# A change to a kernel

A Trainium2 kernel in raw Bass. Each change is traced through the code before it is run; then its result is given, and at the end why.

## The inputs

From the reference program:

~~~python
D_MODEL = 1024
BATCH = 1
SEQ = 256
DEPTH = 2
EXPAND = 2
D_INNER = EXPAND * D_MODEL
N_MEM = 256
EPS = 1e-6
NEG = -1e30
BIG = 1e30
POOL_WINDOWS = (2, 4, 8, 16)
POOL_WIDTH = 3 * D_INNER // 8
POOL_GROUP = POOL_WIDTH // len(POOL_WINDOWS)
RET_HEADS = 4
RET_DK = 128
RET_DV = 192
RET_CHUNK = 128
ROPE_BASE = 10000.0
MEM_HEADS = 4
MEM_DH = 128
MEM_WIDTH = MEM_HEADS * MEM_DH
NSA_HEADS = 12
NSA_KV = 2
NSA_HPG = NSA_HEADS // NSA_KV
NSA_DH = 128
CMP_BLOCK = 32
CMP_STRIDE = 16
CMP_HIDDEN = 256
SLC_BLOCK = 64
SLC_TOPK = 8
WINDOW = 512
NSA_QBLOCK = 32
REL_BUCKETS = 32
REL_MAX_DIST = 128
EVEN_SPLITS = (POOL_WIDTH, RET_HEADS * RET_DK, RET_HEADS * RET_DK, RET_HEADS * RET_DV, MEM_WIDTH, D_INNER)
ODD_SPLITS = (NSA_HEADS * NSA_DH,) + (NSA_KV * NSA_DH,) * 6 + (3 * NSA_HEADS, MEM_WIDTH, D_INNER)
EVEN_COLS = sum(EVEN_SPLITS)
ODD_COLS = sum(ODD_SPLITS)
GRID_W = 64
NA_HEADS = 8
NA_HEAD_DIM = 64
NA_WIN_ROWS = 8
NA_WIN_COLS = 16
MLA_HEADS = 8
MLA_Q_RANK = 384
def setup_inputs(seed=0):
    out = dict(first_inputs(seed))
    for name, value in second_inputs(seed + 1).items():
        if name != "x":
            out[name + "_2"] = value
    return out
def setup_inputs(seed=0):
    import zlib
    import numpy as np
    out = dict(_drawn_inputs(seed))
    spreads = {}
    factors = {'mem_norm_g': 8.0,
     'od_cmp_pe': 3.039,
     'od_cmp_b1': 8.0,
     'norm_mix_2': 7.392,
     'na_rpb_2': 6.171,
     'mla_q_norm_2': 8.0,
     'mla_kv_norm_2': 8.0,
     'norm_moe_2': 3.784,
     'norm_ple_2': 178.154,
     'norm_final_2': 181.211}
    for name, (base, spread) in spreads.items():
        noise = np.random.default_rng([zlib.crc32(name.encode()), seed]).standard_normal(out[name].shape)
        drawn = base * np.exp(spread * noise) if base else spread * noise
        out[name] = __import__('jax').numpy.asarray(drawn.astype(out[name].dtype))
    for name, factor in factors.items():
        out[name] = (out[name] * factor).astype(out[name].dtype)
    return out
~~~

## The kernel

This version passes the check below. Parts that the changes do not touch are left out, as marked.

~~~python
from contextlib import ExitStack
import numpy as np
import concourse.bass as bass
from concourse import mybir
ALU = mybir.AluOpType
ACT = mybir.ActivationFunctionType
F32 = mybir.dt.float32
AX = mybir.AxisListType.X
P = 128
T = 256
TT = T // P
D = 1024
KC = D // P
EPS = 1e-6
NEG = -1e30
RING = 12
SLOT = 2048
RH, RDK, RDV = 4, 128, 192
HALFV = RDV // 2
MH = 4
NH, NKV, HPG = 12, 2, 6
CB, CS, NCMP = 32, 16, 15
BUCKETS = 32
WIN = (2, 4, 8, 16)
PAD = 16
CPAD = 32
BIASW = 384
LAYERS = 2
NAH, NAD = 8, 64
NADR, NADC = 15, 31
GRIDW = 64
MLH, MLN, MLR, MLV = 8, 64, 32, 64
QR, KVR = 384, 256
NE, CAP = 16, 32
NBIAS = 5 * NADC + GRIDW
GC_MEM, GC_EVEN, GC_ODD, GC_POOL, GC_B1, GC_L = 0, 8, 16, 24, 32, 36
GL = 29
# ... lines 38 to 40 left out
    cols = [np.eye(P, dtype=np.float32)]
    at = {"ident": (0, P)}
    def put(name, a):
        a = np.asarray(a, np.float32).reshape(P, -1)
        at[name] = (sum(c.shape[1] for c in cols), a.shape[1])
        cols.append(a)
    tok = np.arange(T).reshape(TT, P).T
# ... lines 48 to 56 left out
    first = np.arange(PAD)
# ... lines 58 to 74 left out
    big = 16 + (np.log(np.maximum(n, 1).astype(np.float32) / 16) / np.log(128 / 16) * 16).astype(np.int32)
# ... lines 76 to 82 left out
    def __init__(self, eng, sem):
        self.eng, self.sem, self.base, self.n, self.saved = eng, sem, 0, 0, []
    def link(self, ins):
        self.n += 1
        ins.then_inc(self.sem, 1)
        self.eng.wait_ge(self.sem, self.base + self.n)
    def enter(self, i, stride):
        self.saved.append((self.base, self.n, stride))
        self.base, self.n = self.base + self.n + i * stride, 0
    def leave(self, trips):
        base, n, stride = self.saved.pop()
        assert self.n == stride, ("steps of a loop's body", self.n, stride)
        self.base, self.n = base, n + trips * stride
class Ring:
    def __init__(self):
        self.n, self.extra, self.saved = 0, 0, []
    def next(self):
        n = self.n
        self.n += 1
        return n % RING, n // RING + 1 + self.extra, n
# ... lines 103 to 107 left out
        start, extra, units = self.saved.pop()
# ... lines 109 to 112 left out
    take = lambda: [fill.pop(0)] if fill else []
# ... lines 114 to 121 left out
EVEN = ([("norm", 0), ("normT", 0), ("norm", 1), ("uT", 0)] + proj("e_mk", 0) + [("normT", 1)]
        + proj("e_mk", 1) + proj("e_mv", 0) + [("bias", 0), ("uT", 1)] + proj("e_xq", 0, 1) + proj("e_mv", 1)
        + attention(MH, proj("e_gate", 8, 9) + proj("e_rq", 0, 1) + proj("e_rk", 0))
        + proj("e_rk", 1) + proj("e_rv", 0) + [("qkT", i) for i in range(4)] + proj("e_rv", 1, 2)
        + proj("e_za", 0)
        + [("RS", 0)] + proj("e_gate", 4) + [("RS", 1), ("RO", 0)] + proj("e_gate", 5)
# ... lines 128 to 131 left out
ODD = ([("norm", 2)] + proj("o_mk", 0, 1) + [("normT", 2)] + proj("o_mv", 0) + [("uT", 2)] + proj("o_xq", 0, 1) + proj("o_mv", 1)
       + attention(MH, proj("o_gate", 6, 7) + proj("o_kc", 0) + proj("o_vc", 0) + proj("o_ks", 0))
       + proj("o_kw", 0) + [("cmp", 0)] + proj("o_vs", 0) + [("cmpT", 0)] + proj("o_vw", 0) + proj("o_gl", 0)
       + proj("o_q", 0) + [("cmpO", 0)]
       + [("NS", 0)] + proj("o_q", 1)
       + [e for h, f in enumerate([("o_gate", 0), ("o_q", 2), ("o_gate", 1), ("o_q", 3), ("o_gate", 2), ("o_q", 4),
# ... lines 138 to 144 left out
LAYER = (proj("naq", 0, 1) + proj("nak", 0, 1) + proj("nav", 0, 1)
         + [(e[0], e[1]) if e[0] != "proj" else e for e in _NA[:-1]] + [("latent", 0)] + proj("gb", 0) + _NA[-1:]
         + [("LN", 0)] + proj("wq", 0, 1, 2, 3) + proj("wkv", 0, 1, 2, 3, 4, 5) + [("QT", i) for i in range(4)]
         + [(e[0], e[1] + NAH) if e[0] != "proj" else e for e in _ML]
         + [("pT", 0)] + proj("yb", 0, 1, 2, 3) + [("out", 2)])
PLE_W = proj("pw", 0, 1, 2, 3)
PLE_G = proj("pg", 0, 1, 2, 3)
FIRST_TASKS = [e[1:] for e in EVEN + ODD if e[0] == "proj"]
LAYER_TASKS = [e[1:] for e in LAYER + PLE_W + PLE_G if e[0] == "proj"]
PBANKS = 3
# ... lines 155 to 160 left out
    before = len(range(b, len(FIRST_TASKS), PBANKS))
    per = len(range(b, len(LAYER_TASKS), PBANKS))
    return k, b, before + k // PBANKS + 1 + l * per
OUT_ROWS = {0: [(1536 + 256 * i, P) for i in range(2)] + [(768 + 192 * i, HALFV) for i in range(4)]
            + [(192 * i, HALFV) for i in range(4)],
# ... lines 166 to 172 stand in the diff
        n = SHARE.get(name, 1)
# ... lines 174 to 181 left out
FIRST_UNITS = [u for e in EVEN + ODD for u in units_of(e)]
# ... lines 183 to 197 stand in the diff
        rpb_rows = nc.dram_tensor("rpb_rows", [LAYERS, P, NAH, NBIAS], F32, kind="Internal").ap()
        top = [0]
        def take(words):
            top[0] += words
            assert top[0] <= WORDS, top[0]
            return top[0] - words
        def view(off, rows, *dims, start=0):
            n = int(np.prod(dims))
            v = big[start:start + rows, off:off + n]
            if len(dims) == 1:
                return v
            names = "abcd"[:len(dims)]
            return v.rearrange(f"p ({' '.join(names)}) -> p {' '.join(names)}",
                               **{c: d for c, d in zip(names, dims)})
        def strided(off, rows, *dims):
            return bass.AP(big, off, [[WORDS, rows]] + [list(d) for d in dims])
# ... lines 214 to 220 stand in the diff
            o, n = at[name]
# ... lines 222 to 225 left out
        gl = view(take(GL), P, GL)
# ... lines 227 to 234 left out
        G_at = take(20 * T)
        G = view(G_at, P, 20, T)
        memx = view(G_at, P, TT, D)
        memT_at = take(KC * T)
        memT = view(memT_at, P, KC, T)
# ... lines 240 to 245 left out
        xq_at = take(3072)
        e_xq, e_mk, e_mv = (view(xq_at + 1024 * i, P, *d) for i, d in enumerate([(4, T), (4, T), (TT, 512)]))
        pooled = view(xq_at, HALFV, 8, T)
        rr_at = take(2048)
        rr = view(rr_at, P, 2, TT, 512)
# ... lines 251 to 258 stand in the diff
        gnr = view(gst + 32, P, 2, TT)
        rot = view(u_at, P, 2, TT, 4, 64)
        top[0] = arena
# ... lines 262 to 268 stand in the diff
        sx_at = take(3072)
        S_W = 528
        kvc = view(sx_at, P, 2, NKV, T)
        X_at = sx_at + 2 * NKV * T
        Xc = view(X_at, P, 2, CB, CPAD)
# ... lines 274 to 283 stand in the diff
        top[0] = memT_at
        na_at = take(3072)
        naq, nak, nav = (view(na_at + 1024 * i, P, *d) for i, d in enumerate([(4, T), (4, T), (TT, 512)]))
# ... lines 287 to 290 left out
        F_at = take(NAH * NBIAS)
# ... lines 292 to 304 stand in the diff
        prep = view(na_at + 512, P, TT, 4, CAP)
# ... lines 306 to 313 left out
        pT = view(B_at + 1536, P, TT, T)
# ... lines 315 to 319 left out
        consts_in, mem_in, x_in, rows_in, table_in = (sem(n) for n in ("consts_in", "mem_in", "x_in", "rows_in", "table_in"))
        decay_in, biasrow_out, biasT_in, finalg_in, lastg_in = (
# ... lines 322 to 327 stand in the diff
        norm_ss, norm_rstd, u_ready = sem("norm_ss"), sem("norm_rstd"), sem("u_ready")
        uT_psum, uT_ready = sem("uT_psum"), sem("uT_ready")
        proj_done = sem("proj_done")
        evict = [sem(f"evicted{b}") for b in range(PBANKS)]
        tanh_ready = sem("tanh_ready")
        sc_done, negmax, exp_done, recip_done = sem("scores_done"), sem("negmax"), sem("exp_done"), sem("recip_done")
        probs_ready, pT_psum, pT_ready, pv_done, pv_read = (
            sem(n) for n in ("probs_ready", "pT_psum", "pT_ready", "pv_done", "pv_read"))
# ... lines 336 to 340 left out
        pooled_ready = sem("pooled")
# ... lines 342 to 370 left out
        def wait_evicted(eng, l, name, i):
            _, b, n = task_at(l, name, i)
            eng.wait_ge(evict[b], n)
        def bank_of(l, name, i):
# ... lines 375 to 380 stand in the diff
            return j if l is None else 4 + j + 3 * l
        def normT_at(l, j):
            return j if l is None else 3 + j + 3 * l
# ... lines 384 to 398 left out
        G_OF = {"e_gate": lambda i: (HALFV, 2 * i) if i < 8 else (P, 16 + 2 * (i - 8)),
# ... lines 400 to 403 left out
        def _(sp):
# ... lines 405 to 409 left out
            o_off = dict(o_q=0, o_kc=1536, o_vc=1792, o_ks=2048, o_vs=2304, o_kw=2560, o_vw=2816, o_gl=3072,
                         o_xq=3108, o_gate=3620)
            l_off = dict(naq=0, nak=512, nav=1024, ql=1536, kvl=1920, kr=2176, ga=2208, gb=3232)
            def slot_view(s, rows, *dims):
# ... lines 414 to 426 stand in the diff
                name, i = unit[0], unit[1]
# ... lines 428 to 450 left out
                if unit == ("o_kc", 0):
                    wait_done(sp, None, "o_mv", 1)
                    g = a["final_g"]
                    sp.dma_start(finalg, bass.AP(g.tensor, 0, [[0, P], [1, D]])).then_inc(finalg_in, 16)
            def flat(m, *lead):
# ... lines 456 to 480 stand in the diff
                        tall_l(a["w_out_2"], l, D, 0, D, OUT_ROWS[2][unit[2]][0], 256)
                with sp.Fori(0, NE) as e:
# ... lines 483 to 487 left out
                    for half in range(2):
                        for fb in range(2):
                            src = flat(a["moe_w2_2"])[bass.ds(le * D, D), half * 512:(half + 1) * 512]
# ... lines 491 to 497 stand in the diff
            sp.dma_start(lastg, bass.AP(g.tensor, 0, [[0, P], [1, D]])).then_inc(lastg_in, 16)
# ... lines 499 to 502 left out
        def _(pe):
# ... lines 504 to 519 stand in the diff
            def tr(dst, src):
                rows = src.shape[0]
                return nc.tensor.transpose(dst, src, ident[0:rows, 0:rows])
            def norm_T(l, j):
                pe.wait_ge(u_ready, 2 * (normT_at(l, j) + 1))
                for b in range(4):
# ... lines 526 to 529 left out
# ... lines 530 to 574 stand in the diff
                        ins = U.mark(mm(bank[:, 0:384], lnq[:, kk, (i % 2) * P:(i % 2 + 1) * P], wv[:, kk, :],
# ... lines 576 to 590 left out
                elif name in ("ya", "yb"):
                    src = naT if name == "ya" else mlT
                    if name == "ya" and i == 0:
# ... lines 594 to 606 stand in the diff
# ... lines 607 to 659 left out
            def out_proj(l, j):
# ... lines 661 to 675 left out
# ... lines 676 to 681 stand in the diff
# ... lines 682 to 694 left out
            for j, plan in enumerate((EVEN, ODD)):
                kind = "eo"[j]
                P_, _ = (e_P, e_pT) if j == 0 else (o_P, o_pT)
# ... lines 698 to 974 left out
        def _(act):
# ... lines 976 to 994 left out
            def norm_in(l, j, src):
                wait_norm_src(act, l, j)
# ... lines 997 to 1002 stand in the diff
                    for k in (2 * b, 2 * b + 1):
                        A(dst[:, k, :], banks[4 + b][:, (k % 2) * T:(k % 2 + 1) * T], ACT.Copy,
                          scale=gains[:, k:k + 1]).then_inc(uT_ready, 1)
            def copy(dst, src, s):
                return A(dst, src, ACT.Copy).then_inc(s, 1)
            COPY = {
# ... lines 1009 to 1024 left out
            TANH = {"o_gl": lambda i, b: (gts, b[:, :, 0:3 * NH]),
                    "ga": lambda i, b: (G[:, 2 * i:2 * i + 2, :], b),
                    "gb": lambda i, b: (G[:, 8 + 2 * i:10 + 2 * i, :], b)}
            def evacuate(l, name, i):
                bank = bank_of(l, name, i)
                b = bank[:, :].rearrange("p (t c) -> p t c", t=2)
                if name in G_OF:
                    gi = GATES.index((name, i))
                    r = G_OF[name](i)[0]
                    wait_done(act, l, name, i)
                    if gi >= 2:
                        wait_evicted(act, l, *GATES[gi - 2])
                    A(th[0:r, gi % 2], b[0:r], ACT.Tanh, scale=0.5).then_inc(tanh_ready, 1)
                elif name in COPY:
                    wait_done(act, l, name, i)
                    if name == "e_za":
                        act.wait_ge(rows_clear, 3)
                        if i:
                            act.wait_ge(pooled_ready, i)
                    dst, src = COPY[name](i, b)
                    inc_evicted(A(dst, src, ACT.Copy), l, name, i)
                elif name in TANH:
                    wait_done(act, l, name, i)
                    dst, src = TANH[name](i, b)
                    inc_evicted(A(dst, src, ACT.Tanh, scale=0.5), l, name, i)
                elif name == "wq":
                    wait_done(act, l, name, i)
                    dst = Q[:, i % 2, 4 * (i // 2):4 * (i // 2) + 4, :]
                    inc_evicted(A(dst, bank[:, 0:384].rearrange("p (h c) -> p h c", h=4), ACT.Copy), l, name, i)
                elif name == "wkv":
                    wait_done(act, l, name, i)
                    if i % 3 < 2:
                        h0 = 4 * (i // 3) + 2 * (i % 3)
                        ins = A(KT[0:MLN, h0:h0 + 2, :], b[0:MLN], ACT.Copy)
                    else:
                        ins = A(mlv[:, :, 256 * (i // 3):256 * (i // 3) + 256], b, ACT.Copy)
                    inc_evicted(ins, l, name, i)
                elif name == "pg":
                    wait_done(act, l, name, i)
                    if i >= 2:
                        act.wait_ge(x_ple, TT + 4 * l + i - 1)
                    inc_evicted(A(th[:, i % 2], b, ACT.Tanh, scale=0.5), l, name, i)
# ... lines 1067 to 1074 left out
            def copy_pT(h, i, dst):
                act.wait_ge(pT_psum, i + 1)
                if not isinstance(i, int) or i >= 2:
# ... lines 1078 to 1084 stand in the diff
                    if what == "proj":
                        evacuate(None, *entry[1:])
                    elif what == "norm":
                        norm_in(None, h, NORM[h][0])
                        if h == 2:
                            act.wait_ge(biastile_out, 16)
                            act.dma_start(view(biasT_at, P, NH, BIASW), bias_tiles).then_inc(biasT_in, 16)
# ... lines 1092 to 1098 stand in the diff
                        rpb = a["na_rpb_2"]
# ... lines 1100 to 1142 left out
                    elif what == "NT":
# ... lines 1144 to 1150 left out
                        copy(view(pa + 768, NCMP, 256), banks[6][0:NCMP, 256:512], n_pT)
# ... lines 1152 to 1157 stand in the diff
                act.dma_start(rw, a["w_router_2"].rearrange("l d e -> (l d) e")[bass.ds(l * D, D), :]
# ... lines 1159 to 1169 stand in the diff
                    elif what == "T":
# ... lines 1171 to 1185 left out
                with act.Fori(0, NE) as e:
# ... lines 1187 to 1190 left out
                    A(mth, banks[5][:, 0:256], ACT.Tanh, scale=0.5).then_inc(th_ready, 1)
                    act.wait_ge(hT_psum, m + 1)
# ... lines 1193 to 1202 stand in the diff
        def _(dve):
# ... lines 1204 to 1210 left out
            def norm_rows(l, j, src):
                norm_stats(l, j, src)
                V.tensor_scalar(u[:, 1, :], src[:, 1, :], rstd[:, 1:2], None, ALU.mult).then_inc(u_ready, 1)
            def norm_cols(l, j, dst, gains):
                for b in (0, 1):
                    dve.wait_ge(uT_psum, 4 * normT_at(l, j) + b + 1)
                    V.tensor_tensor(dst[:, 2 * b:2 * b + 2, :], banks[4 + b][:, :].rearrange("p (k c) -> p k c", k=2),
                                    gains[:, 2 * b:2 * b + 2].unsqueeze(2).broadcast_to([P, 2, T]),
                                    ALU.mult).then_inc(uT_ready, 1)
                dve.wait_ge(uT_ready, 6 * (normT_at(l, j) + 1))
# ... lines 1221 to 1226 stand in the diff
                    V.scalar_tensor_tensor(out=x[:, t, :], in0=x[:, t, :], scalar=rstd[:, t:t + 1], in1=g,
# ... lines 1228 to 1237 left out
            def evacuate(l, name, i):
                evacuate_task(l, name, i)
                if name in G_OF or name in ("e_rq", "e_rk", "pool", "ya"):
                    wait_evicted(dve, l, name, i)
# ... lines 1242 to 1315 left out
            def add_out(l, j):
                for c in range(4):
                    dve.wait_ge(wout_done, 4 * out_at(l, j) + c + 1)
                    xs = x[:, c // 2, (c % 2) * 512:(c % 2 + 1) * 512]
# ... lines 1320 to 1326 stand in the diff
                        evacuate(None, *entry[1:])
                    elif what == "norm":
                        norm_rows(None, h, NORM[h][0])
                        if h == 0:
                            dve.wait_ge(setup_psum, 1)
                            V.tensor_copy(gT, banks[3][:, 0:GROWS]).then_inc(setup_sb, 1)
# ... lines 1333 to 1339 stand in the diff
                        dve.wait_ge(setup_sb, 3)
# ... lines 1341 to 1343 left out
                    elif what == "V":
                        dve.wait_ge(pv_done, h + MH * j + 1)
                        wait_evicted(dve, None, *(("e_gate", 8 + h // 2) if j == 0 else ("o_gate", 6 + h // 2)))
# ... lines 1347 to 1441 left out
            norm_last(None, 3, finalg, x_ple)
# ... lines 1443 to 1454 stand in the diff
                        dve.wait_ge(pT_psum, i - 1)
# ... lines 1456 to 1536 left out
                with dve.Fori(0, NE) as e:
# ... lines 1538 to 1553 left out
                    for half in range(2):
                        for t in range(TT):
                            dve.wait_ge(scattered, 4 * m + 2 * half + t + 1)
                            xs = x[:, t, half * 512:(half + 1) * 512]
# ... lines 1558 to 1566 stand in the diff
        @block.gpsimd
        def _(pool):
            g = nc.gpsimd
# ... lines 1570 to 1576 stand in the diff
                pool.wait_ge(norm_ss, 2 * (norm_at(l, j) + 1))
                if l is not None:
                    stand(pool)
                steps.link(g.tensor_scalar(ms, ss, 1.0 / D, EPS, ALU.mult, ALU.add))
                g.tensor_tensor(rstd, ms, neghalf[:, 0:2], ALU.pow).then_inc(norm_rstd, 1)
# ... lines 1582 to 1585 left out
            for j, plan in enumerate((EVEN, ODD)):
                for entry in plan:
# ... lines 1588 to 1596 left out
# ... lines 1597 to 1602 stand in the diff
                            steps.link(g.tensor_tensor(d_[:, :, PAD:], s_[:, :, PAD:], s_[:, :, PAD - w_:PAD - w_ + T],
# ... lines 1604 to 1621 left out
            with pool.Fori(0, LAYERS) as l:
# ... lines 1623 to 1651 left out
# ... lines 1652 to 1658 stand in the diff
# ... lines 1659 to 1664 left out
    consts, at, decay, hot = const_arrays()
# ... lines 1666 to 1673 left out
~~~

## The check

Each version is built for the chip and then run in the instruction-level simulator with its race detector on. The run must end, and the outputs must be finite and agree with the reference within bounds. A version can fail by a data race, a semaphore race, a deadlock, NaN or inf, wrong values, a read of memory that it has not written, or a refusal by the build. The simulator fills memory that was never written with NaN and refuses most reads of bytes that still belong to an earlier tile.

## Change 1, to the kernel above

~~~diff
--- before.py
+++ after.py
@@ -166,7 +166,9 @@
             1: [(128 * c, P) for c in (12, 14, 0, 2, 4, 6, 8, 10)],
             2: [(256 * i, P) for i in range(4)]}
 OUT_CHUNKS = {0: [16, 18, 8, 10, 12, 14, 0, 2, 4, 6], 1: [12, 14, 0, 2, 4, 6, 8, 10], 2: [0, 2, 4, 6]}
-SHARE = {"pool": 4, "wq": 2, "wkv": 3, "ya": 2, "yb": 2, "pw": 2}
+SHARE = {"pool": 4, "wq": 2, "wkv": 3, "ya": 2, "yb": 2}
+SPLIT = {"e_xq", "e_gate", "e_rq", "e_rk", "e_rv", "e_za", "o_xq", "o_gate", "o_q", "o_kc", "o_vc", "o_ks", "o_vs",
+         "o_kw", "o_vw", "o_gl", "naq", "nak", "nav", "ql", "kvl", "kr", "ga", "gb", "pg"}
 def units_of(entry):
     if entry[0] == "proj":
         name, i = entry[1:]
@@ -183,15 +185,61 @@
 LAYER_UNITS = [u for e in LAYER + PLE_W for u in units_of(e)]
 MOE_UNITS = 12
 PLE_UNITS = [u for e in PLE_G for u in units_of(e)]
-PER_LAYER = len(LAYER_UNITS) + NE * MOE_UNITS + len(PLE_UNITS)
+def slots_of(units, start=0):
+    at = {}
+    for u in units:
+        at[u] = start
+        start += 1 + (u[0] in SPLIT)
+    return at, start
+FIRST_AT, FIRST_SLOTS = slots_of(FIRST_UNITS)
+LAYER_AT, _n = slots_of(LAYER_UNITS)
+PLE_AT, PER_LAYER = slots_of(PLE_UNITS, _n + NE * MOE_UNITS)
+LAYER_AT.update(PLE_AT)
+SPLIT_FIRST = [u for u in FIRST_UNITS if u[0] in SPLIT]
+SPLIT_LAYER = [u for u in LAYER_UNITS + PLE_UNITS if u[0] in SPLIT]
+AHEAD = 2
+def with_splits(plan, at):
+    projs = [k for k, e in enumerate(plan) if e[0] == "proj"]
+    put = {}
+    for n, k in enumerate(projs):
+        name, i = plan[k][1:]
+        if name in SPLIT:
+            high = at[(name, i)] + 1
+            where = k
+            for m in range(n - 1, max(n - 1 - AHEAD, -1), -1):
+                u, v = plan[projs[m]][1:]
+                if m == 0:
+                    break
+                u, v = plan[projs[m - 1]][1:]
+                if high - at[(u, v // SHARE.get(u, 1))] > RING - 1:
+                    break
+                where = projs[m]
+            if n < AHEAD and at is not FIRST_AT:
+                where = 0
+            put.setdefault(where, []).append(("split", name, i))
+    out = []
+    for k, e in enumerate(plan):
+        out += put.get(k, []) + [e]
+    return out
+_FIRST = with_splits(EVEN + ODD, FIRST_AT)
+_cut = _FIRST.index(("out", 0)) + 1
+EVEN_PLAN, ODD_PLAN = _FIRST[:_cut], _FIRST[_cut:]
+LAYER_PLAN = with_splits(LAYER, LAYER_AT)
+PLE_PLAN = with_splits(PLE_G, PLE_AT)
+LAYER_HEAD = next(n for n, e in enumerate(LAYER_PLAN) if e[0] != "split")
+PLE_HEAD = next(n for n, e in enumerate(PLE_PLAN) if e[0] != "split")
 def build(nc, a, out, at):
     ctx = ExitStack()
     with ctx:
         def sem(name):
             return ctx.enter_context(nc.semaphore(name))
+        start = (nc.sbuf_base + 31) // 32 * 32
         ring = ctx.enter_context(nc.sbuf_tensor("ring", [P, RING * SLOT], F32))
         WORDS = 28500
         big = ctx.enter_context(nc.sbuf_tensor("big", [P, WORDS], F32))
+        R32 = mybir.dt.float32r
+        ring_r = nc.alloc_sbuf_tensor_at("ring_r", [P, RING * SLOT], R32, offset=start)
+        big_r = nc.alloc_sbuf_tensor_at("big_r", [P, WORDS], R32, offset=start + 4 * RING * SLOT)
         banks = [ctx.enter_context(nc.psum_tensor(f"bank{i}", [P, 512], F32)) for i in range(8)]
         scratch = nc.dram_tensor("bias_rows", [NH, 512], F32, kind="Internal").ap()
         bias_tiles = nc.dram_tensor("bias_tiles", [P, NH, BIASW], F32, kind="Internal").ap()
@@ -214,7 +262,11 @@
         x = view(take(TT * D), P, TT, D)
         u_at = take(TT * D)
         u = view(u_at, P, TT, D)
+        uT_at = top[0]
         uT = view(take(KC * T), P, KC, T)
+        uTh = view(take(KC * T), P, KC, T)
+        uT_r, uTh_r = (big_r[:, v_at:v_at + KC * T].rearrange("p (k t) -> p k t", k=KC)
+                       for v_at in (uT_at, uT_at + KC * T))
         ncon = sum(n for _, n in at.values())
         con_at = take(ncon)
         def con(name):
@@ -251,8 +303,8 @@
         att = view(rr_at, P, 2, TT, T)
         on = view(rr_at + 1024, P, 2, TT, RDV)
         rv = view(take(TT * RH * RDV), P, TT, RH * RDV)
-        z_at = take(3 * 2 * (PAD + T))
-        zb = [view(z_at + i * 2 * (PAD + T), HALFV, 2, PAD + T) for i in range(3)]
+        z_at = take(2 * 2 * (PAD + T))
+        zb = [view(z, HALFV, 2, PAD + T) for z in (z_at, xq_at + 2048, z_at + 2 * (PAD + T))]
         decay = view(take(RH * T), P, RH, T)
         gst = take(2 * TT * 6 + 2 * TT * 2 + 8)
         gn6, gn2 = view(gst, P, 2, TT, 6), view(gst + 24, P, 2, TT, 2)
@@ -262,7 +314,7 @@
         qT_at = take(NH * T)
         qT = view(qT_at, P, NH, T)
         o_xq, o_mk, o_mv = (view(qT_at + 1024 * i, P, *d) for i, d in enumerate([(4, T), (4, T), (TT, 512)]))
-        ksw = view(take(2 * NKV * T), P, 2, NKV, T)
+        ksw = view(memT_at + D, P, 2, NKV, T)
         vsw_at = G_at + 16 * T
         vsw = view(vsw_at, P, 2, TT, NKV * P)
         biasT_at = take(NH * BIASW)
@@ -274,10 +326,10 @@
         hs = view(qT_at + 10 * T, P, 2, T)
         o_P, o_pT = view(X_at, P, 2, TT, T), view(u_at, P, 2, TT, T)
         npT = [u_at + 1024 * i for i in range(2)]
-        cz_at = take(4 * 64)
+        cz_at = sx_at + 4 * S_W
         cz, ct = view(cz_at, P, 4, 32), view(cz_at + 128, P, 4, 32)
-        kcmp = view(take(32), P, 32)
-        vcmp = view(take(256), NCMP, NKV, P)
+        kcmp = view(cz_at + 256, P, 32)
+        vcmp = view(cz_at + 288, NCMP, NKV, P)
         gts = view(take(TT * 3 * NH), P, TT, 3 * NH)
         nst = take(4 * 2 * 6)
         nnm, nsum, nrs, nfac = (view(nst + 12 * i, P, 2, TT, 3) for i in range(4))
@@ -292,13 +344,13 @@
         Fb = view(F_at, P, NAH, NBIAS)
         Q = view(F_at, P, TT, MLH, MLN + MLR)
         ql, kvl = view(take(TT * QR), P, TT, QR), view(take(TT * KVR), P, TT, KVR)
-        lnq, lnkv = view(take(3 * T), P, 3, T), view(take(2 * T), P, 2, T)
-        mlv = view(take(1024), P, TT, 512)
+        lnq, lnkv = view(take(3 * T), P, 3, T), view(G_at + 18 * T, P, 2, T)
+        mlv = view(na_at + 1024, P, TT, 512)
         naT = view(take(1024), P, 4, T)
         krr, krb = view(take(64), P, TT, MLR), view(take(64), P, TT, MLR)
         rp_at = take(4 * 128)
         rw = view(take(128), P, KC, NE)
-        ptile = view(take(512), P, TT, T)
+        ptile = view(G_at + 16 * T, P, TT, T)
         b_S, b_pT = view(u_at, P, 2, TT, T), view(u_at + 1024, P, 2, TT, T)
         xg = view(na_at, P, KC, CAP)
         comb = view(na_at + 256, P, T)
@@ -322,6 +374,8 @@
             sem(n) for n in ("decay_in", "biasrow_out", "biasT_in", "finalg_in", "lastg_in"))
         rpb_out, biastile_out = sem("rpb_out"), sem("biastile_out")
         side_in = sem("side_in")
+        lo_ready = sem("weights_low")
+        uTh_ready = sem("uT_high")
         units_in = [sem(f"unit_in{s}") for s in range(RING)]
         begun = sem("weights_begun")
         rows_clear, setup_psum, setup_sb = sem("rows_clear"), sem("setup_psum"), sem("setup_sb")
@@ -375,6 +429,23 @@
             return banks[task_at(l, name, i)[1]]
         def inc_evicted(ins, l, name, i):
             return ins.then_inc(evict[task_at(l, name, i)[1]], 1)
+        def slot_at(l, unit, second=False):
+            if l is None:
+                n = FIRST_AT[unit] + second
+                return n % RING, n // RING + 1, n - RING + 2 if n >= RING else None
+            n = FIRST_SLOTS + LAYER_AT[unit] + second
+            return n % RING, n // RING + 1 + l * (PER_LAYER // RING), n - RING + 2 + l * PER_LAYER
+        def split_at(l, unit):
+            return SPLIT_FIRST.index(unit) if l is None else \
+                len(SPLIT_FIRST) + SPLIT_LAYER.index(unit) + l * len(SPLIT_LAYER)
+        def words_of(name):
+            return KC * {"e_za": 2 * HALFV, "o_gl": 3 * NH, "ql": 192, "kr": MLR}.get(name, 256)
+        def width_of(name, i):
+            return KC * 2 * HALFV if name == "e_gate" and i < 8 else words_of(name)
+        def slot_words(s, n, words=ring):
+            return words[:, s * SLOT:s * SLOT + n]
+        def split_norm(l, j):
+            return j - 1 if l is None else 2 + j // 2 + 2 * l
         def att_at(l, h):
             return h if l is None else 2 * MH + h + l * (NAH + MLH)
         def norm_at(l, j):
@@ -414,13 +485,15 @@
                 v = ring[0:rows, s * SLOT:s * SLOT + int(np.prod(dims))]
                 return v.rearrange("p (a b) -> p a b", a=dims[0]) if len(dims) == 2 else \
                     v.rearrange("p (a b c) -> p a b c", a=dims[0], b=dims[1])
-            def load(src, rows, *dims):
+            def load(src, rows, *dims, split=False):
                 s, rnd, n = w.next()
                 if n >= RING:
                     sp.wait_ge(begun, n - RING + 2 + (rnd - n // RING - 1) * RING)
                 sp.dma_start(slot_view(s, rows, *dims), src).then_inc(units_in[s], 16)
+                if split:
+                    w.next()
             def tall(m, c0, n):
-                load(m[:, c0:c0 + n].rearrange("(k p) c -> p k c", p=P), P, KC, n)
+                load(m[:, c0:c0 + n].rearrange("(k p) c -> p k c", p=P), P, KC, n, split=name in SPLIT)
             def wide(m, r0, rows):
                 load(m[r0:r0 + 2 * rows, :].rearrange("(k p) c -> p k c", p=rows), rows, 2, D)
             for unit in FIRST_UNITS:
@@ -456,25 +529,26 @@
                 return m.rearrange("l e d f -> (l e d) f") if len(m.shape) == 4 else m.rearrange("l d f -> (l d) f")
             def rows_of(m, l, n, r0, rows, c0, cols):
                 return flat(m)[bass.ds(l * n + r0, rows), c0:c0 + cols]
-            def tall_l(m, l, n, c0, cols, r0=0, rows=None):
+            def tall_l(m, l, n, c0, cols, r0=0, rows=None, split=False):
                 rows = rows or n
-                load(rows_of(m, l, n, r0, rows, c0, cols).rearrange("(k p) c -> p k c", p=P), P, rows // P, cols)
+                load(rows_of(m, l, n, r0, rows, c0, cols).rearrange("(k p) c -> p k c", p=P), P, rows // P, cols,
+                     split=split)
             with sp.Fori(0, LAYERS) as l:
                 w.enter(l, PER_LAYER)
                 for unit in LAYER_UNITS:
                     name, i = unit[0], unit[1]
                     if name == "ql":
-                        tall_l(a["w_in_2"], l, D, l_off[name] + 192 * i, 192)
+                        tall_l(a["w_in_2"], l, D, l_off[name] + 192 * i, 192, split=True)
                     elif name == "kr":
-                        tall_l(a["w_in_2"], l, D, l_off[name], MLR)
+                        tall_l(a["w_in_2"], l, D, l_off[name], MLR, split=True)
                     elif name in l_off:
-                        tall_l(a["w_in_2"], l, D, l_off[name] + 256 * i, 256)
+                        tall_l(a["w_in_2"], l, D, l_off[name] + 256 * i, 256, split=True)
                     elif name == "wq":
                         tall_l(a["mla_wq_up_2"], l, QR, 384 * i, 384)
                     elif name == "wkv":
                         tall_l(a["mla_wkv_up_2"], l, KVR, 512 * i, 512)
                     elif name == "pw":
-                        tall_l(a["ple_w_2"], l, 256, 512 * i, 512)
+                        tall_l(a["ple_w_2"], l, 256, 256 * i, 256)
                     elif name in ("ya", "yb"):
                         tall_l(a["w_na_o_2"] if name == "ya" else a["w_mla_o_2"], l, 512, 512 * i, 512)
                     else:
@@ -491,7 +565,7 @@
                             load(src.rearrange("(j b p) c -> b p j c", b=2, p=P)[fb], P, 4, 512)
                     w.leave(NE)
                 for name, i in PLE_UNITS:
-                    tall_l(a["ple_gate_w_2"], l, D, 256 * i, 256)
+                    tall_l(a["ple_gate_w_2"], l, D, 256 * i, 256, split=True)
                 w.leave(LAYERS)
             sp.wait_ge(x_ready, 4 * (2 + LAYERS))
             g = a["norm_final_2"]
@@ -504,16 +578,25 @@
             mm = nc.tensor.matmul
             w = Ring()
             class Unit:
-                def __init__(s):
+                before = 1
+                def __init__(s, l=None, split=None):
                     s.slot, rnd, _ = w.next()
-                    pe.wait_ge(units_in[s.slot], 16 * rnd)
-                    s.first = True
+                    if split:
+                        pe.wait_ge(lo_ready, split_at(l, split) + 1)
+                        s.high = w.next()[0]
+                    else:
+                        pe.wait_ge(units_in[s.slot], 16 * rnd)
+                    s.first, s.step = True, Unit.before
+                    Unit.before = 2 if split else 1
                 def at(s, rows, *dims):
                     v = ring[0:rows, s.slot * SLOT:s.slot * SLOT + int(np.prod(dims))]
                     return v.rearrange("p (a b) -> p a b", a=dims[0])
+                def parts(s, n):
+                    return [slot_words(x_, KC * n, ring_r).rearrange("p (a b) -> p a b", a=KC) for x_ in (s.slot, s.high)]
                 def mark(s, ins):
                     if s.first:
-                        ins.then_inc(begun, 1)
+                        if s.step:
+                            ins.then_inc(begun, s.step)
                         s.first = False
                     return ins
             unit = [None]
@@ -530,45 +613,64 @@
                     ins.then_inc(uT_psum, 1)
             def wait_uT(l, j):
                 pe.wait_ge(uT_ready, 6 * (normT_at(l, j) + 1))
-            def feat(bank, wv, width, src, k_n, chunks=2):
+            def product(dst, terms, start, stop):
+                for n, (lhsT, rhs) in enumerate(terms):
+                    ins = unit[0].mark(mm(dst, lhsT, rhs, start=start and n == 0, stop=stop and n == len(terms) - 1))
+                return ins
+            def feat(bank, n, src, k_n, chunks=2, wv=None):
+                width = n // chunks
                 for c in range(chunks):
+                    cols = slice(c * width, (c + 1) * width)
                     for k in range(k_n):
-                        ins = unit[0].mark(mm(bank[0:width, c * T:(c + 1) * T], wv[:, k, c * width:(c + 1) * width],
-                                              src[:, k, :], start=k == 0, stop=k == k_n - 1))
+                        if src is uT:
+                            lo, hi = unit[0].parts(n)
+                            wh, wl, xh, xl = hi[:, k, cols], lo[:, k, cols], uTh_r[:, k, :], uT_r[:, k, :]
+                            terms = [(wh, xh), (wh, xl), (wl, xh)]
+                        else:
+                            terms = [((unit[0].at(P, k_n, n) if wv is None else wv)[:, k, cols], src[:, k, :])]
+                        ins = product(bank[0:width, c * T:(c + 1) * T], terms, k == 0, k == k_n - 1)
                 return ins
-            def tok(bank, wv, n, src, k_n, c0=0):
+            def tok(bank, n, src, k_n):
                 for t in range(TT):
+                    toks = slice(t * P, (t + 1) * P)
                     for k in range(k_n):
-                        ins = unit[0].mark(mm(bank[:, t * T:t * T + n], src[:, k, t * P:(t + 1) * P],
-                                              wv[:, k, c0:c0 + n], start=k == 0, stop=k == k_n - 1))
+                        if src is uT:
+                            lo, hi = unit[0].parts(n)
+                            wh, wl, xh, xl = hi[:, k, :], lo[:, k, :], uTh_r[:, k, toks], uT_r[:, k, toks]
+                            terms = [(xh, wh), (xl, wh), (xh, wl)]
+                        else:
+                            terms = [(src[:, k, toks], unit[0].at(P, k_n, n)[:, k, :])]
+                        ins = product(bank[:, t * T:t * T + n], terms, k == 0, k == k_n - 1)
                 return ins
             def project(l, name, i):
                 k, b, n = task_at(l, name, i)
                 if i % SHARE.get(name, 1) == 0:
-                    unit[0] = Unit()
+                    unit[0] = Unit(l, (name, i) if name in SPLIT else None)
+                    if l is not None and (name, i) == ("naq", 0):
+                        unit[0].step = 2
                 if not isinstance(n, int) or n > 1:
                     pe.wait_ge(evict[b], n - 1)
                 if name in ("o_mk", "o_mv", "pw"):
                     pe.wait_ge(x_ready, 4 * out_at(l, 2 if name == "pw" else 0) + b + 1)
                 bank, U = banks[b], unit[0]
                 if name in ("e_mk", "o_mk"):
-                    ins = feat(bank, U.at(P, KC, 256), P, memT, KC)
+                    ins = feat(bank, 256, memT, KC)
                 elif name in ("e_mv", "o_mv"):
-                    ins = tok(bank, U.at(P, KC, 256), 256, memT, KC)
+                    ins = tok(bank, 256, memT, KC)
                 elif name == "e_za" or (name == "e_gate" and i < 8):
-                    ins = feat(bank, U.at(P, KC, 2 * HALFV), HALFV, uT, KC)
+                    ins = feat(bank, 2 * HALFV, uT, KC)
                 elif name in ("e_rq", "e_rk", "e_rv", "o_vs", "o_vw", "nav", "kvl"):
-                    ins = tok(bank, U.at(P, KC, 256), 256, uT, KC)
+                    ins = tok(bank, 256, uT, KC)
                 elif name == "o_gl":
-                    ins = tok(bank, U.at(P, KC, 3 * NH), 3 * NH, uT, KC)
+                    ins = tok(bank, 3 * NH, uT, KC)
                 elif name == "ql":
-                    ins = tok(bank, U.at(P, KC, 192), 192, uT, KC)
+                    ins = tok(bank, 192, uT, KC)
                 elif name == "kr":
-                    ins = tok(bank, U.at(P, KC, MLR), MLR, uT, KC)
+                    ins = tok(bank, MLR, uT, KC)
                 elif name == "pool":
                     pe.wait_ge(pooled_ready, i + 1)
                     wv = U.at(HALFV, 8, 2 * HALFV)
-                    ins = feat(bank, wv[:, 2 * i:2 * i + 2, :], HALFV, pooled[:, 2 * i:2 * i + 2, :], 2)
+                    ins = feat(bank, 2 * HALFV, pooled[:, 2 * i:2 * i + 2, :], 2, wv=wv[:, 2 * i:2 * i + 2, :])
                 elif name == "wq":
                     wv = U.at(P, 3, 384)
                     for kk in range(3):
@@ -594,13 +696,13 @@
                         pe.wait_ge(pv_read, att_at(l, NAH - 1) + 1)
                     if name == "yb" and i == 0:
                         pe.wait_ge(pv_read, att_at(l, NAH + MLH - 1) + 1)
-                    ins = feat(bank, U.at(P, 4, 512)[:, :, (i % 2) * 256:(i % 2 + 1) * 256], P, src, 4)
+                    ins = feat(bank, 256, src, 4, wv=U.at(P, 4, 512)[:, :, (i % 2) * 256:(i % 2 + 1) * 256])
                 elif name == "pw":
-                    ins = tok(bank, U.at(P, 2, 512), 256, pT, 2, (i % 2) * 256)
+                    ins = tok(bank, 256, pT, 2)
                 elif name == "pg":
-                    ins = tok(bank, U.at(P, KC, 256), 256, uT, KC)
+                    ins = tok(bank, 256, uT, KC)
                 else:
-                    ins = feat(bank, U.at(P, KC, 256), P, uT, KC)
+                    ins = feat(bank, 256, uT, KC)
                 ins.then_inc(proj_done, 1)
             def scores(l, h, i, kind):
                 bank = banks[3 + h % 2]
@@ -676,6 +778,8 @@
                 n = len(OUT_ROWS[j])
                 for i, (_, rows) in enumerate(OUT_ROWS[j]):
                     U = Unit()
+                    if j == 1 and i == n - 1:
+                        U.step = 0
                     if j == 1 and i >= 2:
                         pe.wait_ge(n_y, 2 * (i - 2) + 2)
                     wv = U.at(rows, 2, D)
@@ -997,6 +1101,21 @@
                 A(u[:, 0, :], src[:, 0, :], ACT.Square, accum_out=ss[:, 0:1]).then_inc(norm_ss, 1)
                 act.wait_ge(norm_rstd, norm_at(l, j) + 1)
                 A(u[:, 0, :], src[:, 0, :], ACT.Copy, scale=rstd[:, 0:1]).then_inc(u_ready, 1)
+            def split(l, name, i):
+                unit = (name, i)
+                s0, rnd, _ = slot_at(l, unit)
+                s1, _, free = slot_at(l, unit, True)
+                act.wait_ge(units_in[s0], 16 * rnd)
+                if free is not None:
+                    act.wait_ge(begun, free)
+                n = width_of(name, i)
+                A(slot_words(s1, n, ring_r), slot_words(s0, n), ACT.Copy).then_inc(units_in[s1], 16)
+            def norm_high(l, j, gains):
+                for b in (2, 3):
+                    act.wait_ge(uT_psum, 4 * normT_at(l, j) + b + 1)
+                    for k in (2 * b, 2 * b + 1):
+                        A(uTh_r[:, k, :], banks[4 + b][:, (k % 2) * T:(k % 2 + 1) * T], ACT.Copy,
+                          scale=gains[:, k:k + 1]).then_inc(uTh_ready, 1)
             def norm_out(l, j, dst, gains):
                 for b in (2, 3):
                     act.wait_ge(uT_psum, 4 * normT_at(l, j) + b + 1)
@@ -1078,7 +1197,7 @@
                     act.wait_ge(pv_done, i - 1)
                 copy(dst[:, h % 2].rearrange("p t c -> p (t c)"), banks[5 + h % 2][:, :], pT_ready)
             NORM = {0: (memx, memT, gT[:, GC_MEM:]), 1: (x, uT, gT[:, GC_EVEN:]), 2: (x, uT, gT[:, GC_ODD:])}
-            for j, plan in enumerate((EVEN, ODD)):
+            for j, plan in enumerate((EVEN_PLAN, ODD_PLAN)):
                 P_, pT_ = (e_P, e_pT) if j == 0 else (o_P, o_pT)
                 for entry in plan:
                     what, h = entry[0], entry[1]
@@ -1092,7 +1211,12 @@
                     elif what == "normT":
                         if h == 0:
                             act.wait_ge(setup_sb, 2)
-                        norm_out(None, h, *NORM[h][1:])
+                        if h:
+                            norm_high(None, h, NORM[h][2])
+                        else:
+                            norm_out(None, h, *NORM[h][1:])
+                    elif what == "split":
+                        split(None, *entry[1:])
                     elif what == "bias":
                         act.wait_ge(setup_sb, 3)
                         act.dma_start(scratch, brow).then_inc(biasrow_out, 16)
@@ -1152,6 +1276,8 @@
             wait_norm_src(act, None, 3)
             A(u[:, 0, :], x[:, 0, :], ACT.Square, accum_out=ss[:, 0:1]).then_inc(norm_ss, 1)
             with act.Fori(0, LAYERS) as l:
+                for entry in LAYER_PLAN[:LAYER_HEAD]:
+                    split(l, *entry[1:])
                 norm_in(l, 0, x)
                 act.wait_ge(rpb_out, 16 * 2 * LAYERS)
                 act.dma_start(Fb, rpb_rows.rearrange("l p h n -> (l p) h n")[bass.ds(l * P, P)]).then_inc(side_in, 16)
@@ -1159,11 +1285,13 @@
                               .rearrange("(k p) e -> p k e", p=P)).then_inc(side_in, 16)
                 act.dma_start(ptile, a["p_2"].rearrange("l o t c -> (l o t) c")[bass.ds(l * T, T), :]
                               .rearrange("(k p) c -> p k c", p=P)).then_inc(side_in, 16)
-                norm_out(l, 0, uT, gl)
-                for entry in LAYER:
+                norm_high(l, 0, gl)
+                for entry in LAYER_PLAN[LAYER_HEAD:]:
                     what, h = entry[0], entry[1]
                     if what == "proj":
                         evacuate(l, *entry[1:])
+                    elif what == "split":
+                        split(l, *entry[1:])
                     elif what == "S":
                         na = h < NAH
                         exps(h, att_at(l, h), b_S, 1.0 if na else (MLN + MLR) ** -0.5, not na)
@@ -1193,10 +1321,15 @@
                     copy(hT, banks[7][:, 0:256], hT_ready)
                     act.wait_ge(down_done, 2 * m + 1)
                     copy(ob[:, 0:512], banks[5][:, :], ob_ready)
+                for entry in PLE_PLAN[:PLE_HEAD]:
+                    split(l, *entry[1:])
                 norm_in(l, 2, x)
-                norm_out(l, 2, uT, gl[:, 16:])
-                for entry in PLE_G:
-                    evacuate(l, *entry[1:])
+                norm_high(l, 2, gl[:, 16:])
+                for entry in PLE_PLAN[PLE_HEAD:]:
+                    if entry[0] == "split":
+                        split(l, *entry[1:])
+                    else:
+                        evacuate(l, *entry[1:])
             wait_norm_src(act, LAYERS, 0)
             A(u[:, 0, :], x[:, 0, :], ACT.Square, accum_out=ss[:, 0:1]).then_inc(norm_ss, 1)
         @block.vector
@@ -1221,6 +1354,30 @@
             def norm(l, j, src, dst, gains):
                 norm_rows(l, j, src)
                 norm_cols(l, j, dst, gains)
+            def norm_parts(l, j, gains):
+                base = 4 * normT_at(l, j)
+                for b in (0, 1):
+                    dve.wait_ge(uT_psum, base + b + 1)
+                    steps.link(V.tensor_tensor(uTh_r[:, 2 * b:2 * b + 2, :],
+                                               banks[4 + b][:, :].rearrange("p (k c) -> p k c", k=2),
+                                               gains[:, 2 * b:2 * b + 2].unsqueeze(2).broadcast_to([P, 2, T]), ALU.mult))
+                for k in range(KC):
+                    if k >= 4:
+                        dve.wait_ge(uTh_ready, 4 * split_norm(l, j) + k - 3)
+                    ins = V.scalar_tensor_tensor(
+                        out=uT_r[:, k, :], in0=banks[4 + k // 2][:, (k % 2) * T:(k % 2 + 1) * T],
+                        scalar=gains[:, k:k + 1], in1=uTh[:, k, :], op0=ALU.mult, op1=ALU.subtract)
+                    if k >= 2:
+                        ins.then_inc(uT_ready, 1)
+                dve.wait_ge(uT_ready, 6 * (normT_at(l, j) + 1))
+            def split(l, name, i):
+                unit = (name, i)
+                s0, _, _ = slot_at(l, unit)
+                s1, rnd, _ = slot_at(l, unit, True)
+                dve.wait_ge(units_in[s1], 16 * rnd)
+                n = width_of(name, i)
+                V.tensor_tensor(slot_words(s0, n, ring_r), slot_words(s0, n), slot_words(s1, n),
+                                ALU.subtract).then_inc(lo_ready, 1)
             def norm_last(l, j, g, signal):
                 norm_stats(l, j, x)
                 for t in range(TT):
@@ -1320,7 +1477,7 @@
                     done(dve, V.scalar_tensor_tensor(out=xs, in0=banks[c][:, :], scalar=0.5, in1=xs, op0=ALU.mult,
                                                      op1=ALU.add), x_ready, 4 * out_at(l, j) + c + 1)
             NORM = {0: (memx, memT, gT[:, GC_MEM:]), 1: (x, uT, gT[:, GC_EVEN:]), 2: (x, uT, gT[:, GC_ODD:])}
-            for j, plan in enumerate((EVEN, ODD)):
+            for j, plan in enumerate((EVEN_PLAN, ODD_PLAN)):
                 for entry in plan:
                     what, h = entry[0], entry[1]
                     if what == "proj":
@@ -1333,7 +1490,12 @@
                             V.tensor_copy(view(peT_at, P, 64), banks[3][:, P:P + 64]).then_inc(setup_sb, 1)
                             dve.wait_ge(setup_sb, 2)
                     elif what == "normT":
-                        norm_cols(None, h, *NORM[h][1:])
+                        if h:
+                            norm_parts(None, h, NORM[h][2])
+                        else:
+                            norm_cols(None, h, *NORM[h][1:])
+                    elif what == "split":
+                        split(None, *entry[1:])
                     elif what == "bias":
                         dve.wait_ge(setup_psum, 2)
                         V.tensor_copy(brow, banks[3][0:NH, :]).then_inc(setup_sb, 1)
@@ -1443,12 +1605,17 @@
             with dve.Fori(0, LAYERS) as l:
                 steps.enter(l, STEPS_LAYER)
                 done(dve, V.tensor_copy(gl, gT[:, bass.ds(GC_L + l * GL, GL)]), gl_ready, l + 1)
-                norm(l, 0, x, uT, gl)
-                for entry in LAYER:
+                for entry in LAYER_PLAN[:LAYER_HEAD]:
+                    split(l, *entry[1:])
+                norm_rows(l, 0, x)
+                norm_parts(l, 0, gl)
+                for entry in LAYER_PLAN[LAYER_HEAD:]:
                     what, h = entry[0], entry[1]
                     i = att_at(l, h) if what in "STV" else None
                     if what == "proj":
                         evacuate(l, *entry[1:])
+                    elif what == "split":
+                        split(l, *entry[1:])
                     elif what == "S" and h < NAH:
                         dve.wait_ge(nabias, NAH * l + h + 1)
                         dve.wait_ge(sc_done, i + 1)
@@ -1558,9 +1725,15 @@
                             V.tensor_tensor(xs, banks[2 * t + half][:, :], xs, ALU.add).then_inc(x_acc, 1)
                             dve.wait_ge(x_acc, 4 * m + 2 * half + t + 1)
                     steps.leave(NE)
-                norm(l, 2, x, uT, gl[:, 16:])
-                for entry in PLE_G:
-                    evacuate(l, *entry[1:])
+                for entry in PLE_PLAN[:PLE_HEAD]:
+                    split(l, *entry[1:])
+                norm_rows(l, 2, x)
+                norm_parts(l, 2, gl[:, 16:])
+                for entry in PLE_PLAN[PLE_HEAD:]:
+                    if entry[0] == "split":
+                        split(l, *entry[1:])
+                    else:
+                        evacuate(l, *entry[1:])
                 steps.leave(LAYERS)
             dve.wait_ge(lastg_in, 16)
             norm_last(LAYERS, 0, lastg, y_out)
@@ -1570,7 +1743,7 @@
             steps = Steps(pool, g_step)
             g.memset(grow, 0.0).then_inc(rows_clear, 1)
             g.memset(table, 1.0).then_inc(rows_clear, 1)
-            g.memset(view(z_at, HALFV, 6, PAD + T)[:, :, 0:PAD], 0.0).then_inc(rows_clear, 1)
+            g.memset(view(z_at, HALFV, 4, PAD + T)[:, :, 0:PAD], 0.0).then_inc(rows_clear, 1)
             pool.wait_ge(consts_in, 16)
             neghalf = con("neghalf")
             def norm(l, j):
@@ -1597,6 +1770,8 @@
                     elif entry[1:2] == ("e_za",):
                         i = entry[2]
                         wait_evicted(pool, None, "e_za", i)
+                        if i == 0:
+                            steps.link(g.memset(zb[1][:, :, 0:PAD], 0.0))
                         s_, w_ = zb[0], 1
                         for n in range(i + 1):
                             d_ = zb[1 + n % 2]
@@ -1652,7 +1827,7 @@
                 norm(l, 2)
                 steps.leave(LAYERS)
             norm(LAYERS, 0)
-STEPS_LAYER, POOL_LAYER = 67, 5
+STEPS_LAYER, POOL_LAYER = 71, 5
 _INS = ["x", "mem", "norm_g", "final_g", "mem_norm_g", "rel_bias", "ev_w_in", "ev_pool_w", "ev_pool_scale",
         "ev_w_mem_kv", "ev_w_out", "od_w_in", "od_cmp_pe", "od_cmp_w1", "od_cmp_b1", "od_cmp_w2", "od_w_mem_kv",
         "od_w_out", "p_2", "norm_mix_2", "w_in_2", "na_rpb_2", "mla_q_norm_2", "mla_wq_up_2", "mla_kv_norm_2",
~~~

### Trace

1. Hunks in order.
- `SHARE` drops `pw`; `SPLIT` names units that take two ring slots.
- `slots_of`, `with_splits`, the `*_PLAN` lists, `PER_LAYER` recomputed.
- `ring_r`, `big_r`: float32r tensors placed at `start`, over `ring` and `big`.
- `uTh` (2048 words), views `uT_r`, `uTh_r`.
- Re-aliasing: `zb[1]` to `xq_at + 2048`, `ksw` to `memT_at + D`, `cz_at` to `sx_at + 4 * S_W`, `lnkv` to `G_at + 18 * T`, `mlv` to `na_at + 1024`, `ptile` to `G_at + 16 * T`.
- Semaphores `lo_ready`, `uTh_ready`; helpers `slot_at`, `split_at`, `split_norm`.
- SP `load` skips a slot on a split; `pw` loads become 256 wide.
- PE `Unit` waits on `lo_ready`, increments `begun` by `step`; `feat` and `tok` issue three float32r matmuls per k.
- ACT `split`, `norm_high`; DVE `split`, `norm_parts`; pool memsets; `STEPS_LAYER` 67 to 71.

2. Space and aliases. `WORDS` is unchanged: 98,304 + 114,000 = 212,304 bytes. `big_r` at `start + 98304` matches `big` if the allocator places `ring` at `start`; 98,304 is a multiple of 32. The `take` total cannot be formed. The Trainium skill does not say how a simulator treats two tensors over the same bytes.

3. Ring counts, first part. SPLIT membership and `src is uT` agree: `mk`, `mv`, `pool`, `wq`, `wkv`, `ya`, `yb`, `pw` are unsplit; `pg` and the `else` branch use uT and are split. Unit 0 marks `begun` by 1; each later unit marks the width of the unit before. After a unit starting at slot s marks, `begun` = s + 1. SP waits `begun >= n - RING + 2`, so a unit starting at slot n − 11 or later has begun, and the owner of slot n − 12 has ended, given that matmuls complete in program order (the Trainium skill, PSUM — Partial Sum Buffer). ACT's `free` uses the same formula for the high slot. `units_in[s1]` gets 16 from ACT per round, so each slot still gains 16 per round.

4. Ring counts at the loop edge. Let F = `FIRST_SLOTS`. The last out unit of j = 1 sits at F − 1 with `step = 0`; the unit before it sits at F − 2, so `begun` = F − 1. `naq 0` adds 2, giving F + 1 at l = 0. At l = 1 the previous unit is `pg 3`, width 2, so 2 is right. The deferred mark lowers `begun` by one until `naq 0`. Head splits are `naq 0` and `naq 1`, high slots F + 1 and F + 3, needing F − 9 and F − 7: met. SP's load at F + 10 needs F and is only delayed. PLE head: `pg 0`, `pg 1` at s, s + 2; `begun` = s after the last MoE unit, enough.

5. `PER_LAYER % RING`. Layer: naq, nak, nav 6 units, ga 4, gb 4, ql 2, kvl 1, kr 1 = 18 split = 36 slots; wq 2, wkv 2, ya 2, yb 2, out 4, pw 4 = 16; MoE 192; pg 8. Total 252 = 21 × 12. The old total 18 + 14 + 192 + 4 = 228 = 19 × 12 supports these counts.

6. Split lookahead: can ACT wait on a mark that needs a later ACT step? A split placed before proj m needs `begun >= high − 10`; once proj m − 1's unit has begun, `begun >= at + 1`, and the test `high - at > RING - 1` breaks otherwise. The default `where = k` has no test, but the high slot is then adjacent unless many non-proj units (cmp, out) lie between, and those mark too. DVE `split` waits on `units_in[s1]` from ACT at the same plan position. Order of `lo_ready`: splits sharing a position are appended in n order; a later proj could land earlier than a previous one only if its test passed where the earlier failed, yet a larger `high` fails sooner at the same m. Order holds. The parts of the plans are left out.

7. Norm counts. `norm_parts` increments `uT_ready` for k = 2..7, six times, matching `6 * (normT_at + 1)`. `split_norm`: first part h = 1, 2 give 0, 1; l = 0 gives 2, 3; l = 1 gives 4, 5; four `uTh_ready` each. Links: 2 per call, 2 calls per layer, 67 + 4 = 71. k = 0, 1 carry no increment; they precede k = 2 on the same FIFO queue. The MoE norm (j = 1) is in lines left out and still writes uT in fp32.

8. PSUM in `norm_parts`. DVE reads bank 6 at k = 4, columns 0:256, after `uTh_ready >= base + 1`. ACT increments once for k = 4, then reads bank 6 columns 256:512 for k = 5 with no wait on DVE. Both are 128 partitions wide. At k = 6 the same holds for bank 7: DVE waits for base + 3 while ACT's k = 7 read of bank 7 runs. The Trainium skill (PSUM — Partial Sum Buffer) states that two engines on one bank and quadrant at once collide, read against read and disjoint columns included. DVE first handles two linked ops and k = 0..3, which may delay it past ACT's k = 5, but no semaphore orders them. In the old code DVE took banks 4, 5 and ACT took 6, 7. This is an unordered pair at the first `("normT", 1)`.

9. Re-aliasing, first part. `zb[1]` covers `xq_at + 2048 .. + 2592`, the `e_mv` region; `pooled` ends at 2048. The pad memset follows `wait_evicted(pool, None, "e_za", 0)`, and `e_za 0` on PE follows the memory attention's PV reads: closed. The initial memset covers 4 rows, `zb[0]` and `zb[2]`. `ksw` = `memT[:, 4:8]`; `o_mv 1` is the last memT matmul and precedes `o_ks`, `o_kw` on PE, whose eviction waits `proj_done`. `cz_at` = 2112, ends at 2112 + 544 = 2656 < 3072, but `Xc` spans 1024..3072 and `o_P` 1024..2048, so `cz`, `kcmp`, `vcmp` overlap `Xc`; the lines that use them are left out.

10. Re-aliasing, layer. `mlv` is `nak` (`na_at + 1024`); `wkv` follows all NA heads on PE. `ga`, `gb` fill G rows 0..15. `ptile` is G rows 16, 17, `lnkv` rows 18, 19. The `ptile` DMA follows `norm_in(l, 0, x)`, after `x` is complete, so earlier `vsw` and G readers have ended through the out projection. No fault here.

11. Operands. ACT and DVE write float32r to SBUF and PE reads it; the Trainium skill names float32r matmuls but states no producer rule. Each float32r read has a writer under the `_r` name: `lo` by DVE, `hi` by ACT, `uT_r`, `uTh_r`. DVE reads `slot_words(s1, n)` and `uTh` under the fp32 name after `_r` writes, ordered by semaphore. Dropping the low × low term is small.

12. Weighing. Counts close in steps 3 to 7, so a deadlock is unlikely. The fault shown in printed lines is step 8: DVE's read of bank 6 (and 7) is not ordered against ACT's read of the other half. The `Xc` overlap depends on unseen lines. Both accesses in step 8 are reads, so a detector that only flags write pairs could let it through; the forecast is the bank conflict.

Verdict before the run: it fails with a data race (chance of passing: 42 in 100).

### Result

The version read memory that it had not written, or went out of bounds.

~~~text
RuntimeError: Attempt to read data for sbuf tensor big (id: 7) accessed memory that's potentially conflicting with
  - big_r_50 (line 242, 
~~~

## Trying a fix

The message refuses a read through `big` of bytes that conflict with `big_r`, whose allocation is line 242; it is cut there, so the reading instruction is not named. Change 1 laid `big_r` over `big`. DVE in `norm_parts` and ACT in `norm_high` write the high part through `uTh_r`, then DVE reads it back in `norm_parts` with `in1=uTh[:, k, :]`, a view of `big`. These bytes then belong to `big_r`, so this is the likely read: the first `("normT", 1)` comes before any split. The same slip stands in DVE's `split`: ACT writes `s1` through `ring_r`, and `slot_words(s1, n)` reads it through `ring`. Each read has to use the name that its producer wrote. The outputs must stay float32r for the matmuls, so the reads change. `slot_words(s0, n)` is right: SP's DMA wrote it through `ring`.

~~~diff
--- before.py
+++ after.py
@@ -1367,5 +1367,5 @@
                     ins = V.scalar_tensor_tensor(
                         out=uT_r[:, k, :], in0=banks[4 + k // 2][:, (k % 2) * T:(k % 2 + 1) * T],
-                        scalar=gains[:, k:k + 1], in1=uTh[:, k, :], op0=ALU.mult, op1=ALU.subtract)
+                        scalar=gains[:, k:k + 1], in1=uTh_r[:, k, :], op0=ALU.mult, op1=ALU.subtract)
                     if k >= 2:
                         ins.then_inc(uT_ready, 1)
@@ -1377,5 +1377,5 @@
                 dve.wait_ge(units_in[s1], 16 * rnd)
                 n = width_of(name, i)
-                V.tensor_tensor(slot_words(s0, n, ring_r), slot_words(s0, n), slot_words(s1, n),
+                V.tensor_tensor(slot_words(s0, n, ring_r), slot_words(s0, n), slot_words(s1, n, ring_r),
                                 ALU.subtract).then_inc(lo_ready, 1)
             def norm_last(l, j, g, signal):
~~~

Both read-backs now use the tensor that wrote the bytes, with the same offsets, waits and counts. PE already reads both parts under the `_r` names, and later writes through `ring` or `uT` precede their reads. If the simulator judges overlap by allocation instead of by the last write, every read of `big` stays refused. The unordered bank reads of step 8 and the overlap with `Xc` could also show next. Chance of passing: 60 in 100.

The patched version failed with a data race.

~~~text
PsumBankConflict: PSUM bank conflict (core 0): DVE READ(bank6) and the earlier Activation READ(bank6) both use PSUM bank 6, partitions 0-31, and nothing orders them: the earlier instruction is Activation instruction #30 and engine DVE is only synchronized with Activation instructions through #29. Two engines may not access one 2048-byte PSUM bank within the same 32-partition quadrant at the same time, reads included and whether or not their bytes overlap (here partitions 0-127 on Activation and 0-127 on DVE): the bank is one single-ported RAM per partition and the hardware does not arbitrate. On trn2 the NEFF runs to completion and NRT reports TRAINIUM_NC_ERROR_TYPE_PSUM_COLLISION (NRT_EXEC_COMPLETED_WITH_ERR, code 1004), a colliding read can return corrupted data and a colliding Activation or DVE write is mostly dropped; measured for every pairing of a PE write, an Activation read or write and a DVE read or write in one block, clean across quadrants and across banks. Order the two with a semaphore wait, or put them on different banks. (neuron-cc's scheduler fences such pairs, in a p
~~~

### A second try, on top of the first

The run shows the first fault gone: the reads under the `_r` names pass, and the one that it hid now shows, the pair of step 8. The message gives DVE's read of bank 6 and Activation instruction 30, the earlier read of that bank, with DVE synchronized only through 29. In `norm_high`, ACT reads bank 6 for k = 4 and for k = 5, with one `uTh_ready` increment each. DVE at k = 4 waits for base + k - 3, base + 1, so 29 is ACT's k = 4 and 30 its k = 5. Bank 7 has the same gap: k = 6 waits for base + 3, while ACT's k = 7 may run. DVE has to wait for both ACT reads of a bank before its own first read there: base + 2 for k = 4 and 5, base + 4 for k = 6 and 7. One line supplies both.

~~~diff
--- before.py
+++ after.py
@@ -1364,5 +1364,5 @@
                 for k in range(KC):
                     if k >= 4:
-                        dve.wait_ge(uTh_ready, 4 * split_norm(l, j) + k - 3)
+                        dve.wait_ge(uTh_ready, 4 * split_norm(l, j) + k - k % 2 - 2)
                     ins = V.scalar_tensor_tensor(
                         out=uT_r[:, k, :], in0=banks[4 + k // 2][:, (k % 2) * T:(k % 2 + 1) * T],
~~~

DVE enters banks 6 and 7 only after ACT's last read of each, and banks 4 and 5 stay DVE's alone. ACT waits for nothing from DVE inside `norm_high`, so no cycle arises, and the four increments per norm meet base + 4. The increments and link counts do not change. The risk lies later: `cz`, `kcmp` and `vcmp` over `Xc`, the other new aliases, and the ring counts at the loop edge, whose users are partly left out. Chance of passing: 66 in 100.

The patched version passed the check.

The run confirms that both faults are gone and the outputs hold; the patched version was not run on a chip. The wait cures the bank pair and adds only the order that it needs: it gives up DVE's read at k = 4 beside ACT's at k = 5, and likewise at 6 and 7. The change in `split` was tested only together with the one in `norm_parts`, so its need is not proven. The code shows no third bank pair there.

## Why change 1 failed

The checker refuses most reads under one tensor's name of bytes last written under another's, whether or not a semaphore orders them. Before the change no second tensor lay over `big` or `ring`, so no read could meet this. The read in `norm_parts` was already ordered by `steps.link` and `uTh_ready`. By the code a chip would read the intended bytes there if the overlay lines up (not run); only the checker objects.

The second fault is one of the chip. The Trainium skill (PSUM — Partial Sum Buffer) says that two engines may not access one bank and quadrant at once, two reads included. The rule goes by bank, so a count per k is too fine: it orders DVE's read after its own `uTh` part but not after ACT's other read of the bank. Before the change `norm_cols` read banks 4 and 5 and `norm_out` read 6 and 7, so the two engines shared none.

The trace in hindsight. Step 11 stood on the first fault and closed it wrongly: "DVE reads `slot_words(s1, n)` and `uTh` under the fp32 name after `_r` writes, ordered by semaphore." It checked order and assumed that order suffices. Step 2 raised the question, "how a simulator treats two tensors over the same bytes", and dropped it, although the check's description says that most reads of bytes that still belong to an earlier tile are refused.

Step 8 was right about banks 6 and 7, and the second run reported bank 6. Step 12 ranked that fault first, yet the k = 0 read of `uTh` precedes the k = 4 read of bank 6 and stops the run before it. Its doubt that a detector might pass two reads was unfounded here.

Step 9's `Xc` overlap stands in the patched version too, which passed; the lines that use it are left out.

To carry over. When a change lays a second tensor over existing SBUF bytes with `alloc_sbuf_tensor_at`, list for each read the tensor name under which those bytes were last written. Most reads under the other name are refused by the simulator even when a semaphore orders them. When two engines come to share a PSUM bank within one 32-partition quadrant, see that each access of the one is ordered against every access of the other there, reads included; count the waits per bank, not per slice of it.
